# A change to a kernel

A Trainium2 kernel in Tile. Each change is traced through the code before it is run; then its result is given, and at the end why.

## The inputs

From the reference program:

~~~python
D_MODEL = 1024
BATCH = 1
SEQ = 512
DEPTH = 1
CHUNK = 64
CONV_WIDTH = D_MODEL // 2
CONV_GROUPS = 8
CONV_K = 3
ATTN_HEADS = 8
HEAD_DIM = 64
ATTN_WIDTH = ATTN_HEADS * HEAD_DIM
N_BRANCH = 2
Q_BLOCK = 128
FFN_HIDDEN = 2816
FFN_CONV_K = 3
EPS = 1e-6
IN_SPLITS = (CONV_WIDTH, CONV_WIDTH, CONV_WIDTH, ATTN_WIDTH, ATTN_WIDTH, ATTN_WIDTH, ATTN_HEADS, N_BRANCH * D_MODEL)
IN_WIDTH = sum(IN_SPLITS)
kernel_name = "hybrid_gated_conv_fox_convffn"
_drawn_inputs = setup_inputs
def setup_inputs(seed: int = 0) -> dict:
    key = jax.random.key(seed)
    ks = jax.random.split(key, 16)
    f32 = jnp.float32
    L = DEPTH
    x = jax.random.normal(ks[0], (BATCH, SEQ, D_MODEL), f32)
    norm_mix_g = 1.0 + 0.02 * jax.random.normal(ks[1], (L, D_MODEL), f32)
    w_in = jax.random.normal(ks[2], (L, D_MODEL, IN_WIDTH), f32) * D_MODEL ** -0.5
    b_f = 2.0 + 0.5 * jax.random.normal(ks[3], (L, ATTN_HEADS), f32)
    b_gate = 0.02 * jax.random.normal(ks[4], (L, N_BRANCH * D_MODEL), f32)
    conv_mix_w = jax.random.normal(ks[5], (L, CONV_K, CONV_WIDTH), f32) * CONV_K ** -0.5
    w_out_conv = jax.random.normal(ks[6], (L, CONV_WIDTH, D_MODEL), f32) * CONV_WIDTH ** -0.5
    w_out_attn = jax.random.normal(ks[7], (L, ATTN_WIDTH, D_MODEL), f32) * ATTN_WIDTH ** -0.5
    w_o = jax.random.normal(ks[8], (L, D_MODEL, D_MODEL), f32) * D_MODEL ** -0.5
    norm_ffn_g = 1.0 + 0.02 * jax.random.normal(ks[9], (L, D_MODEL), f32)
    w_up = jax.random.normal(ks[10], (L, D_MODEL, 2 * FFN_HIDDEN), f32) * D_MODEL ** -0.5
    conv_ffn_w = jax.random.normal(ks[11], (L, FFN_CONV_K, 2 * FFN_HIDDEN), f32) * FFN_CONV_K ** -0.5
    w_down = jax.random.normal(ks[12], (L, FFN_HIDDEN, D_MODEL), f32) * FFN_HIDDEN ** -0.5
    norm_f_g = 1.0 + 0.02 * jax.random.normal(ks[13], (D_MODEL,), f32)
    return {"x": x, "norm_mix_g": norm_mix_g, "w_in": w_in, "b_f": b_f, "b_gate": b_gate,
            "conv_mix_w": conv_mix_w, "w_out_conv": w_out_conv, "w_out_attn": w_out_attn,
            "w_o": w_o, "norm_ffn_g": norm_ffn_g, "w_up": w_up, "conv_ffn_w": conv_ffn_w,
            "w_down": w_down, "norm_f_g": norm_f_g}
def setup_inputs(seed=0):
    import zlib
    import numpy as np
    out = dict(_drawn_inputs(seed))
    spreads = {}
    factors = {'norm_mix_g': 2.673, 'b_gate': 8.0, 'norm_ffn_g': 11.562, 'norm_f_g': 7.506}
    for name, (base, spread) in spreads.items():
        noise = np.random.default_rng([zlib.crc32(name.encode()), seed]).standard_normal(out[name].shape)
        drawn = base * np.exp(spread * noise) if base else spread * noise
        out[name] = __import__('jax').numpy.asarray(drawn.astype(out[name].dtype))
    for name, factor in factors.items():
        out[name] = (out[name] * factor).astype(out[name].dtype)
    return out
~~~

## The kernel

This version passes the check below. Parts that the changes do not touch are left out, as marked.

~~~python
from contextlib import ExitStack
import concourse.bass as bass
import concourse.tile as tile
from concourse import mybir
from concourse.masks import make_identity
from concourse._compat import with_exitstack
F32 = mybir.dt.float32
F32R = mybir.dt.float32r
AF = mybir.ActivationFunctionType
ALU = mybir.AluOpType
P = 128
D = 1024
S = 512
KB = D // P
NT = S // P
H = 8
HD = 64
CW = 512
FFN = 2816
NP = FFN // P
EPS = 1e-6
AHEAD = 3
LOOK = 7
NRAW = {"raw": AHEAD + 1, "rf": 4, "rg": 2}
NWARM = 8
NPP = 4
NCT = 5
BIG = 1e30
PADL, PADR = 16, 120
QK = 48
G1, G2, GF, BG, CM, CF, BF = 0, 8, 16, 24, 40, 52, 184
ME, MO = 185, 186
NV = 187
VW = 4 * HD + H
VB = 4 * HD
VOFF = 64
PADW = {"h": 32, "l": 16}
PHASES = ((0, 12), (12, NP))
NG = 42
NF = 7
STEPS = (
# ... lines 42 to 46 left out
GJ = 0
GATES = tuple(((j, q), (j, q + 1)) for j in range(GJ, KB) for q in (0, 2))
CB = (1,)
CONV = tuple(((c, q), (c, q + 1)) for c in CB for q in (0, 2))
PLAIN = [(m, k) for m in (6, 7) for k in range(*PHASES[1])]
PCUTS = (0, 8, 12, 20)
SUP = ((1, 2, 5), (14, 17))
XF = (26, 0)
UPD = tuple(tuple(((j, q), (j, q + 1)) for j in js for q in (0, 2)) for js in SUP)
DOUBLES = CONV + GATES + UPD[0] + STEPS[0] + UPD[1] + STEPS[1]
NU = [len(CONV + GATES), len(CONV + GATES + UPD[0] + STEPS[0])]
ND = [NU[i] + len(UPD[i]) for i in range(2)]
GROUPS = {"gate": (2, 5, (0, 2, 5, 9, 13, 17, 21, 25, 29)), "up0": (2, 4, 1), "up1": (2, 4, 1), 0: (2, (0, 3, 14, 18, 22, 26), 1), 1: (2, 3, 1)}
@with_exitstack
def block_kernel(ctx, tc, xT, vecs, xv, win, wmix, wo, wup, wst, wdp, outT):
    nc = tc.nc
    PSUM = bass.MemoryType.PSUM
    cp = ctx.enter_context(tc.tile_pool(name="cp", bufs=1))
    wp = ctx.enter_context(tc.tile_pool(name="wp", bufs=2))
    ps = ctx.enter_context(tc.tile_pool(name="ps", bufs=1, space=PSUM))
    def keep(ins):
        return tc.keep_in_program_order(ins)
    def bank(i, name):
        return ps.tile([P, S], F32, tag=f"b{i}", name=name)
    def ring(*ids):
        st = [0]
        def f(name):
            st[0] += 1
            return bank(ids[(st[0] - 1) % len(ids)], name)
        return f
    vec = cp.tile([P, NV], F32, tag="vec", name="vec")
    def col(i):
        return vec[:, i : i + 1]
    ident = cp.tile([P, P], F32, tag="ident", name="ident")
    make_identity(nc, ident)
    ones = cp.tile([P, P], F32, tag="ones", name="ones")
    nc.vector.memset(ones, 1.0)
    onesr = cp.tile([P, P], F32R, tag="onesr", name="onesr")
    nc.vector.tensor_copy(onesr, ones)
    tbl = cp.tile([4 * H, 1], F32, tag="tbl", name="tbl")
# ... lines 87 to 90 left out
    def wi(i):
        return (f"in{i}", win[i], D)
# ... lines 93 to 98 left out
    def step_chunks(n):
        m = len(DOUBLES[n])
        return [(f"P{n}", wst[n, :, : 3 * m * P], 3 * m * P), (f"F{n}", n, 4 * m * P)]
# ... lines 102 to 111 left out
    k_mix = [c[0] for c in stream].index("mix0")
# ... lines 113 to 124 left out
    raws, parts, order = [], [], {}
    pools = {"raw": wp}
    later = []
    held = dict.fromkeys(NRAW, 0)
    def after_split():
        st = ExitStack()
        for ins in order.values():
            st.enter_context(tc.issue_after(ins))
        return st
    def tag_of(k):
        return "raw" if stream[k][0][0] != "F" or k < k_mix else "rf" if k >= ff0 else "rg"
    def load(upto):
        for k in range(len(raws), min(upto, len(stream) - 1) + 1):
            nm, src, ncol = stream[k]
            tag = tag_of(k)
            if held[tag] == NRAW[tag] or tag not in pools:
                return
            held[tag] += 1
            raw = pools[tag].tile([P, D], F32, tag=tag, name=f"raw_{nm}", bufs=NRAW[tag])
            keep(nc.sync.dma_start(raw[:, :ncol], made[src] if nm[0] == "F" else src))
            raws.append(raw[:, :ncol])
    dr = ctx.enter_context(tc.tile_pool(name="dr", bufs=1, space=bass.MemoryType.DRAM))
    made, todo_bg = {}, []
    def make_forms(n0, n1, key, start=0):
# ... lines 149 to 154 left out
        for g, (a, b) in enumerate(zip(cuts, cuts[1:])):
            m = len(DOUBLES[a]) * P
            f = dr.tile([P, b - a, 4 * m], F32, tag=f"f{a}", name=f"f{a}")
# ... lines 158 to 161 left out
            def put(dst, src):
                return lambda: keep(nc.sync.dma_start(dst, src))
            def add(dst, src):
                def f():
                    with tc.issue_after(make_forms.add) if make_forms.add is not None else ExitStack():
                        make_forms.add = keep(nc.gpsimd.dma_start(dst, src, accum_op=ALU.add)).ins
                return f
# ... lines 169 to 173 left out
    make_forms.slot = 0
    make_forms.add = None
    def slot():
        while todo_bg and todo_bg[0][0] <= make_forms.slot:
            todo_bg.pop(0)[1]()
        make_forms.slot += 1
    def run_later(k, us):
        n = 0
        while n < len(later):
            if later[n][0] <= k and later[n][1] <= us + 0.1:
                us -= later[n][1]
                with after_split():
                    later.pop(n)[3]()
            elif later[n][0] <= k:
                return
            else:
                n += 1
    def flush(banks=None):
        def wanted(w):
            return set(w[2]) & set(banks) if banks is not None else True
        while any(map(wanted, later)):
            n = next(n for n, w in enumerate(later) if banks is None or wanted(w) or w[0] < len(parts))
            with after_split():
                later.pop(n)[3]()
    def flush_only(tags):
        while n := [n for n, w in enumerate(later) if set(w[2]) & set(tags)]:
            with after_split():
                later.pop(n[0])[3]()
    def split(hl=None):
        k = len(parts)
        if k == len(stream):
            return
        nm, _, ncol = stream[k]
        load(k + LOOK)
        if hl is None:
            hl = []
            for x in "hl":
                if k == 0:
                    wp.tile([P, PADW[x]], F32, tag=f"pad{x}", name=f"pad_{x}")
                w0 = VOFF if k < KB else 0
                hl.append(wp.tile([P, D], F32R, tag=f"w{x}", name=f"w{x}_{nm}", bufs=2)[:, w0 : w0 + ncol])
        hi, lo = hl
        raw = raws[k]
        cuts = [(slice(0, ncol), raw)] if k else [(slice(VB, ncol), raw[0]), (slice(0, VB), raw[1])]
        if k == 1:
            keep(nc.vector.tensor_copy(hi, raw))
        elif k:
            ins = nc.scalar.activation(hi, raw, AF.Copy)
            order["hi"] = ins.ins
            if k < KB:
                keep(ins)
        for cs, r in cuts:
            if k == 0:
                keep(nc.vector.tensor_copy(hi[:, cs], r))
            ins = nc.vector.tensor_sub(lo[:, cs], r, hi.bitcast(F32)[:, cs])
            order["lo"] = ins.ins
            if k < KB:
                keep(ins)
        if k >= KB:
            held[tag_of(k)] -= 1
        parts.append((hi, lo))
        if any(("e",) in w[2] for w in later):
            run_later(k, {"u": 4.2, "P": 1.6, "F": 1.2}[nm[0]])
            return
        run_later(k, {"u": 1.7, "P": 1.6, "F": 0.75, "i": 3.0, "m": 3.0, "d": 0 if nm == "dp1" else 2.1}.get(nm[0], 3.5))
    def chunk(name, hl=None):
        k = chunk.n
        chunk.n += 1
        assert stream[k][0] == name
        if len(parts) == k:
            split(hl)
        return parts[k]
    chunk.n = 0
    def mm3(out, wh, wl, xh, xl, start, stop):
        n = out.shape[-1]
        cut = [slice(a, a + 2 * P) for a in range(0, n, 2 * P)] if n > 2 * P else [slice(0, n)]
        trio = ((wh, xh), (wl, xh), (wh, xl))
        for i, (w, x) in enumerate(trio):
            for c, cs in enumerate(cut):
                keep(nc.tensor.matmul(
                    out[:, cs], w, x[:, cs],
                    start=start and i == 0 and c == 0,
                    stop=stop and i == 2 and c == len(cut) - 1,
                ))
# ... lines 258 to 265 left out
        for (out, bk, wh, wl, xh, xl, opens, closes), x in todo:
# ... lines 267 to 272 left out
    ex = cp.tile([P, 2 * NT], F32, tag="ex", name="ex")
# ... lines 274 to 276 left out
    def rstd_col(sums, n, bc, name, root=False):
# ... lines 278 to 284 left out
        ms = cp.tile([P, NT], F32, tag="ms", name=f"ms_{name}", bufs=2)
        if root:
            nc.scalar.activation(ms[:, :n], pc[:, :n], AF.Sqrt, scale=1.0 / D, bias=eps)
            rc = cp.tile([P, NT], F32, tag="rc", name=f"rc_{name}", bufs=2)
# ... lines 289 to 291 left out
        rc = cp.tile([P, NT], F32, tag="rc", name=f"rc_{name}", bufs=2)
        nc.gpsimd.tensor_tensor(rc[:, :n], ms[:, :n], ex[:, :n], op=ALU.pow)
        return rc
    def rstd_bc(rc, n, bb, name):
        pb = bank(bb, f"pb_{name}")
        for t in range(n):
            keep(nc.tensor.matmul(
                pb[:, t * P : (t + 1) * P], rc[:, t : t + 1].to_broadcast([P, P]), ident,
                start=True, stop=True,
            ))
        return pb
    def rstd_diag(rc, dh, dl):
        for t in range(NT):
            cs = slice(t * P, (t + 1) * P)
            nc.scalar.activation(dh[:, cs], ident, AF.Copy, scale=rc[:, t : t + 1])
            nc.vector.scalar_tensor_tensor(
                dl[:, cs], ident, rc[:, t : t + 1], dh.bitcast(F32)[:, cs], op0=ALU.mult, op1=ALU.subtract
            )
    def rstd_rows(dh, dl, bb, name):
        pb = bank(bb, f"pb_{name}")
        for i, d in enumerate((dh, dl)):
            for cs in (slice(0, 2 * P), slice(2 * P, S)):
                keep(nc.tensor.matmul(
                    pb[:, cs], onesr, d[:, cs],
                    start=i == 0 and cs.start == 0, stop=i == 1 and cs.start > 0,
                ))
        return pb
    def rstd_sb(pb, name):
        rb = cp.tile([P, S], F32, tag="rb", name=f"rb_{name}")
        nc.scalar.activation(rb, pb, AF.Copy)
        return rb
    ab = ExitStack()
    abp = ab.enter_context(tc.tile_pool(name="abp", bufs=1))
    abp.tile([P, PADL], F32, tag="pad", name="pad_ab")
    xgh = abp.tile([P, KB, S], F32R, tag="xgh", name="xgh")
    xgl = abp.tile([P, KB, S], F32R, tag="xgl", name="xgl")
    oth = abp.tile([P, 4, S], F32R, tag="oth", name="oth")
    otl = abp.tile([P, 4, S], F32R, tag="otl", name="otl")
    ych = abp.tile([P, 4, S], F32R, tag="ych", name="ych")
    ycl = abp.tile([P, 4, S], F32R, tag="ycl", name="ycl")
    yg = ExitStack()
    yp = yg.enter_context(tc.tile_pool(name="yp", bufs=1))
    xt = yp.tile([P, KB, S], F32, tag="xt", name="xt")
    xp0 = ctx.enter_context(tc.tile_pool(name="xp0", bufs=1, side="right"))
    def x_tiles(name):
        t = xp0.tile([P, 2 * KB * S + PADR], F32R, tag="x1hl", name=name)
        h, l = t[:, : KB * S], t[:, KB * S :]
        return h.rearrange("p (a b) -> p a b", b=S), l, l[:, : KB * S].rearrange("p (a b) -> p a b", b=S)
    xvt = xp0.tile([P, 2 * KB * S + PADR], F32, tag="x1hl", name="xv")
    QPOS = (0, 2, 1, 3)
    KOFF = 4 * S + QK
    at = ExitStack()
    ap = at.enter_context(tc.tile_pool(name="ap", bufs=1, side="right"))
    def ct(name):
        return ap.tile([P, S], F32, tag="ct", name=name, bufs=NCT)
    strip = ap.tile([P, S], F32, tag="strip", name="strip")
# ... lines 348 to 357 left out
    v2 = ap.tile([P, NT, 4, 2, 2, HD], F32R, tag="v2", name="v2")
    def pair_of(t, a):
        return t[:, a : a + 2 * S].rearrange("p (a b) -> p a b", b=S)
    ssq = ct("ssq1")
    pa = [bank(t, f"pa{t}") for t in range(NT)]
    pb_ = [bank(4 + t, f"pb{t}") for t in range(NT // 2)]
    pb = [pb_[t // 2][:, (t % 2) * 4 * HD : (t % 2 + 1) * 4 * HD] for t in range(NT)]
    halves = [slice(0, S // 2), slice(S // 2, S)]
    XA, XV = KB + VW, 2 * S + H
# ... lines 367 to 381 left out
    def square_x(kb):
        if kb == 0:
            keep(nc.scalar.activation(ssq, xs[kb], AF.Square))
            return
        sq = ap.tile([P, S], F32, tag="pp", name=f"sq{kb}", bufs=NPP)
        keep(nc.scalar.activation(sq, xs[kb], AF.Square))
        keep(nc.vector.tensor_add(ssq, ssq, sq))
    xq = xt.rearrange("p (q b) (h c) -> p q (b h) c", b=2, h=2)
    def x_sum(q, i):
        b11, b12, b21, b22 = (xq[:, q : q + 2, i, :] for i in range(4))
        if i < 2:
            a, b = ((b11, b11), (b12, b22))[i]
            keep(nc.vector.tensor_sub(a, b, b12))
        else:
            a, b = ((b22, b11), (b21, b22))[i - 2]
            keep(nc.vector.scalar_tensor_tensor(a, b, -1.0, a, op0=ALU.mult, op1=ALU.subtract))
# ... lines 398 to 400 left out
    for kb in range(KB):
# ... lines 402 to 405 left out
        def x_hi():
            for cs in cuts:
                keep(nc.scalar.activation(xgh[:, kb, cs], x[:, cs], AF.Copy, scale=g1[:, kb : kb + 1]))
        if kb == 1:
            x_hi()
        wh, wl = chunk(f"v{kb}")
        if kb != 1:
            x_hi()
# ... lines 414 to 420 left out
        for i in scales[kb]:
            keep(nc.scalar.activation(xt[:, i, :], xs[i], AF.Copy, scale=g1[:, i : i + 1]))
        for i in {KB - 3: (0,), KB - 2: (1,), KB - 1: (2, 3)}.get(kb, ()):
            x_sum(0, i)
        def vmm(t, x, w, start, stop, parts=(0, 1)):
            xk = x[:, kb, t * P : (t + 1) * P]
            if 0 in parts:
                keep(nc.tensor.matmul(pa[t][:, :VW], xk, w[:, VB:], start=start, stop=stop))
            if 1 in parts:
                keep(nc.tensor.matmul(
                    pb[t], xk, w[:, :VB], start=start and t % 2 == 0, stop=stop and t % 2 == 1
                ))
# ... lines 433 to 448 left out
    def proj(idx, name, evac, bank, n=2):
        st = {}
        def part(i):
            if i == 0:
                st["w"] = chunk(f"in{idx}")
                st["p"] = bank(f"p_{name}")
            wh, wl = st["w"]
            for kb in range(KB * i // n, KB * (i + 1) // n):
                ks = slice(kb * P, (kb + 1) * P)
                mm3(st["p"], wh[:, ks], wl[:, ks], xgh[:, kb, :], xgl[:, kb, :], kb == 0, kb == KB - 1)
            if i == n - 1:
                while len(parts) < chunk.n + 2:
                    split()
                with after_split():
                    evac(st["p"])
        return [lambda i=i: part(i) for i in range(n)]
    xth, xtl_, xtl = x_tiles("xtq")
    QB = [xth[:, 2 * i : 2 * i + 2, :] for i in range(2)]
    KBt = [xth[:, 2 * i : 2 * i + 2, :] for i in (2, 3)]
    AUX = (HD, 0)
    for t in (*QB, *KBt):
        tf = t.bitcast(F32)
        nc.gpsimd.memset(tf[HD : HD + 4, 0, :], 1.0)
        nc.gpsimd.memset(tf[:HD, 1, :], 0.0)
        nc.gpsimd.memset(tf[:4, 1, :], 1.0)
    QT, KA = {}, {}
    def put_f(dst, f0, eng):
        eng.dma_start(dst.bitcast(F32), fr[f0 : f0 + H + 1 : H, :].bitcast(F32))
    def evac_qk(pr, isq):
        def f(p):
            nm = f"{'q' if isq else 'k'}{pr}"
            t = ct(f"t_{nm}")
            if isq:
                nc.vector.scalar_tensor_tensor(t, p, -(HD ** -0.5), rb1, op0=ALU.mult, op1=ALU.mult)
            else:
                nc.vector.tensor_mul(t, p, rb1)
            a = pair_of(xtl_, (pr % 2) * 2 * S + (0 if isq else KOFF))
            b = (QB if isq else KBt)[pr % 2]
            (QT if isq else KA)[pr] = a
            af = a.bitcast(F32)
            for e in range(2):
                own, other = slice(e * HD, (e + 1) * HD), slice((1 - e) * HD, (2 - e) * HD)
                second = (b[own, e, :], a[other, e, :])
                cp2, lo = second if isq else second[::-1]
                nc.scalar.activation(a[own, e, :], t[own, :], AF.Copy)
                nc.gpsimd.tensor_scalar(cp2, t[own, :], 1.0, 0.0, op0=ALU.mult, op1=ALU.add)
                nc.vector.tensor_sub(lo, t[own, :], af[own, e, :])
                f0 = 2 * pr + e + (2 * H if isq else 0)
                r = AUX[e] + (0 if isq else 2)
                put_f(b[r : r + 2, e, :], f0, nc.gpsimd if pr else nc.scalar if isq else nc.sync)
        return f
    def taps(u, z, w):
        nc.scalar.activation(u, z, AF.Copy, scale=col(w + 2))
        nc.vector.scalar_tensor_tensor(
            u[:, 1:], z[:, : S - 1], col(w + 1), u[:, 1:], op0=ALU.mult, op1=ALU.add
        )
        nc.vector.scalar_tensor_tensor(
            u[:, 2:], z[:, : S - 2], col(w), u[:, 2:], op0=ALU.mult, op1=ALU.add
        )
    cst, behind = {}, []
    def evac_cc(i):
        def f(p):
            cst[i] = ct(f"cc{i}")
            nc.vector.tensor_mul(cst[i], p, rb1)
        return f
    def evac_cin(i):
        def f(p):
            z, u = ct(f"z{i}"), ct(f"u{i}")
            nc.vector.tensor_mul(z, p, rb1)
            nc.gpsimd.tensor_mul(z, z, cst[i])
            cst[i] = u
            def u_rows():
                cst[i] = xt[:, CB.index(i // 2) * 2 + i % 2, :]
                nc.gpsimd.tensor_mul(cst[i], u, rb1)
            def tap():
                taps(u, z, CM + 3 * i)
                if i // 2 in CB:
                    behind.append(u_rows)
            behind.append(tap)
        return f
    def evac_cb(i):
        def f(p):
            y = ct(f"y{i}")
            nc.vector.tensor_mul(y, p, rb1)
            nc.gpsimd.tensor_mul(y, y, cst[i])
            behind.append(lambda: behind.append(lambda: split_y(i, y)))
        return f
    def split_y(i, y):
        nc.scalar.activation(ych[:, i, :], y, AF.Copy)
        nc.vector.tensor_sub(ycl[:, i, :], y, ych.bitcast(F32)[:, i, :])
    PT, PA = {}, {}
    KR = (HD + 4, P)
    def scores(pr, e, qb):
# ... lines 542 to 549 left out
        m = ap.tile([P, 4], F32, tag="m", name=f"m{pr}{e}{qb}", bufs=6)
# ... lines 551 to 553 left out
        pt = ap.tile([P, S], F32, tag="pp", name=f"pp{pr}{e}{qb}", bufs=NPP)
# ... lines 555 to 561 left out
    def transp(pr, e, qb):
        n = (qb + 1) * P
        half, r = qb // 2, qb % 2
        if r == 0:
            PT[pr, e, half] = [
                ap.tile([P, 2 * half + 2, 2 * P], F32R, tag=f"pt{x}{half}", name=f"pt{x}{pr}{e}{half}", bufs=2)
                for x in "hl"
            ]
        th, tl = PT[pr, e, half]
        pt = PA.pop((pr, e, qb))
        tp = bank_t(f"tp{pr}{e}{qb}")
        for kb in range(qb + 1):
            ks = slice(kb * P, (kb + 1) * P)
            keep(nc.tensor.transpose(tp[:, ks], pt[:, ks], ident))
        rs = slice(r * P, (r + 1) * P)
        src = tp[:, :n].rearrange("p (a b) -> p a b", b=P)
        nc.scalar.activation(th[:, : qb + 1, rs], src, AF.Copy)
        nc.vector.tensor_sub(tl[:, : qb + 1, rs], src, th.bitcast(F32)[:, : qb + 1, rs])
    def attend(pr, half):
        o = acc(f"o{pr}{half}")
        nk = 2 * half + 2
        for e in range(2):
            parts_ = PT.pop((pr, e, half))
            for i, x in enumerate(parts_):
                for kb in range(nk):
# ... lines 587 to 592 left out
        oc = ap.tile([P, 2 * P], F32, tag="oc", name=f"oc{pr}{half}")
# ... lines 594 to 598 left out
        hs = slice(half * 2 * P, (half + 1) * 2 * P)
        nc.scalar.activation(oth[:, pr, hs], oc, AF.Copy)
        nc.vector.tensor_sub(otl[:, pr, hs], oc, oth.bitcast(F32)[:, pr, hs])
    def run_slots(fs):
        for f in fs:
            slot()
            f()
    split()
    split()
    fr = ap.tile([4 * H, S], F32R, tag="fr", name="fr")
    zn = ap.tile([P, NT, 4, H], F32, tag="zn", name="zn")
# ... lines 610 to 614 left out
    z, e, o = (ap.tile([n, S], F32, tag="pp", name=nm, bufs=NPP) for nm in ("fz", "fe", "fo"))
    def forget():
        nc.scalar.activation(e, pz[:n, :], AF.Abs, bias=bf)
        nc.scalar.activation(e, e, AF.Exp, scale=-1.0)
        nc.scalar.activation(e, e, AF.Ln, bias=1.0)
        nc.scalar.activation(tbl, e[:, :1], AF.Exp)
        keep(nc.vector.tensor_scalar(z, pz[:n, :], bf, 0.0, op0=ALU.add, op1=ALU.min))
        x_sum(2, 2)
        keep(nc.vector.tensor_sub(z, z, e))
        x_sum(2, 3)
        nc.gpsimd.memset(o, 1.0)
        nc.vector.tensor_tensor_scan(e, o, z, 0.0, op0=ALU.mult, op1=ALU.add)
    def forget_rows():
        hi = ap.tile([n, S], F32R, tag="ct", name="fh", bufs=NCT)
        nc.scalar.activation(hi, e, AF.Copy)
        nc.vector.tensor_sub(e, e, hi.bitcast(F32))
        nc.vector.tensor_scalar_mul(e, e, mo)
        nc.vector.scalar_tensor_tensor(fr, hi.bitcast(F32), me, e, op0=ALU.mult, op1=ALU.add)
    def evac_v(g, t):
        p = (pa, pb)[g][t]
        src = p[:, : 4 * HD].rearrange("p (a b c) -> p a b c", a=2, b=2)
        pr = slice(2 * g, 2 * g + 2)
        for e in range(2):
            nc.scalar.activation(v2[:, t, pr, e, e, :], src[:, :, e, :], AF.Copy, scale=rc1[:, t : t + 1])
            nc.vector.scalar_tensor_tensor(
                v2[:, t, pr, e, 1 - e, :], src[:, :, e, :], rc1[:, t : t + 1],
                v2.bitcast(F32)[:, t, pr, e, e, :], op0=ALU.mult, op1=ALU.subtract,
            )
# ... lines 643 to 648 left out
    for i in (0, 1):
        x_sum(2, i)
    st = []
    f0, f1 = proj(12, "q0", st.append, ring(7))
    slot()
    f0()
# ... lines 655 to 658 left out
    for t in range(NT):
        keep(nc.tensor.transpose(
            pz[: 4 * H, t * P : (t + 1) * P], zn[:, t].rearrange("p a b -> p (a b)"), ident
        ))
    with after_split():
        forget()
    run_slots(proj(16, "k0", st.append, ring(6)))
    with after_split():
        forget_rows()
        evac_qk(0, True)(st[0])
        evac_qk(0, False)(st[1])
    run_slots(proj(13, "q1", evac_qk(1, True), ring(5)))
    run_slots(proj(17, "k1", evac_qk(1, False), ring(1)))
    acc, bank_s, bank_t = ring(0, 1, 7), ring(2, 3, 4), ring(5, 6)
    xqh, xql = (t.rearrange("p (q b) (h c) -> p q (b h) c", b=2, h=2) for t in (xth, xtl))
    halves_of = "p (h c) -> p h c"
    PROD = (
# ... lines 676 to 678 left out
    def split_next():
        if len(parts) == chunk.n and stream[chunk.n][0] not in ("dp1", "dp2"):
            split()
    open_ = {}
    def seven(doubles, n0, sets, operand, done=None, of="q", tick=False):
        todo, wants = [], {}
        for n, d in enumerate(doubles):
            for kind in "PF":
                prods = []
                for s_, (i, q) in enumerate(d):
                    for f, g, b, h in PROD:
                        if (f < 3) == (kind == "P"):
                            wants.setdefault(f"{kind}{n0 + n}", []).append((of, q))
                            c = 3 * s_ + f if f < 3 else s_ + len(d) * (f - 3)
                            prods.append((c, i, operand(q, g), b, h))
                todo.append((f"{kind}{n0 + n}", prods))
        users = [{(i, b) for _, i, _, b, _ in prods} for _, prods in todo]
        for n, (name, prods) in enumerate(todo):
            if tick and name[0] == "P":
                slot()
            wh, wl = chunk(name)
            flush(wants[name])
            before = set().union(*users[:n])
            after = set().union(*users[n + 1 :])
            out = []
            for c, i, (xh, xl), b, h in prods:
                if i not in open_:
                    flush(sets[i])
                    open_[i] = [bank(x, f"dn{n0}{i}{x}") for x in sets[i]]
                cs = slice(c * P, (c + 1) * P)
                out.append((
                    open_[i][b][:, th[h]], (i, b), wh[:, cs], wl[:, cs], xh, xl,
                    (i, b) not in before, (i, b) not in after,
                ))
            passes(out, len(out))
            if name[0] == "F":
                for i in sorted({i for _, i, *_ in prods}):
                    if (i, 0) not in after:
                        done(i, open_.pop(i), sets[i])
            split_next()
    def mt(name):
        mt.n += 1
        return xt[:, (mt.n - 1) % KB, :]
    mt.n = 2 * len(CB)
    def x_split(q):
        def f():
            p = QPOS[q]
            nc.scalar.activation(xqh[:, p], xq[:, q], AF.Copy)
            nc.vector.tensor_sub(xql[:, p], xq[:, q], xqh.bitcast(F32)[:, p])
        return f
    def gate_form(q, g):
        if g < 3:
            kb, hs = (2 * q, 2 * q + 1, 2 * q + 1)[g], th[(0, 0, 1)[g]]
            return xgh[:, kb, hs], xgl[:, kb, hs]
        i = (0, 3, 1, 2)[g - 3]
        return xqh[:, QPOS[q], i], xql[:, QPOS[q], i]
    def gate_pair(j, gs, conv=False):
        def done(i, banks, ids):
            p23, p45, p16, p7 = banks[0], banks[1], banks[2], banks[3][:, th[0]]
            t = {}
            def z1():
                t["z"] = mt(f"gz{j}")
                nc.scalar.activation(t["z"][:, th[0]], p16[:, th[0]], AF.Copy)
                nc.vector.tensor_add(t["z"][:, th[1]], p16[:, th[1]], t["z"][:, th[0]])
            def m1():
                gs.append(mt(f"ga{j}"))
                nc.vector.tensor_add(gs[0], p23, t["z"])
            def u3():
                t["u"] = mt(f"gu{j}")[:, : 2 * P]
                nc.vector.tensor_add(t["u"], p7, t["z"][:, th[1]])
                nc.vector.tensor_add(gs[0][:, th[1]], p45[:, th[1]], gs[0][:, th[1]])
            def m2():
                gs.append(mt(f"gb{j}"))
                nc.vector.tensor_add(
                    gs[1].rearrange(halves_of, h=2), p45.rearrange(halves_of, h=2),
                    t["u"].unsqueeze(1).to_broadcast([P, 2, 2 * P]),
                )
            def fin(n):
                def y():
                    nc.vector.scalar_tensor_tensor(
                        gs[n], gs[n], (1.0, -1.0)[n], cst[2 * j + n], op0=ALU.mult, op1=ALU.mult
                    )
                    split_y(2 * j + n, gs[n])
                def f():
                    g = gs[n]
                    nc.vector.tensor_mul(g, g, rb1)
                    nc.scalar.activation(g, g, AF.Sigmoid, bias=col(BG + 8 * n + j), scale=(1.0, -1.0)[n])
                return y if conv else f
            for f, us, x in ((z1, 0.42, 2), (m1, 0.7, 0), (u3, 0.85, 3), (m2, 0.7, 1), (fin(0), 1.4 if conv else 0.7, None), (fin(1), 1.4 if conv else 0.7, None)):
                later.append((0, us, (("y", j),) if x is None else (ids[x],), f))
        return done
    GSETS = (7, 5, 2, 6)
    CSETS = ((3, 4, 0, 1),)
    fill = []
    for idx in late:
        kind, i = divmod(idx, 4)
        ev = (evac_cb(i), evac_cc(i), evac_cin(i), evac_qk(i, True), evac_qk(i, False))[kind]
        fill += proj(idx, f"in{idx}", ev, acc, KB)
    nf = len(fill)
    units = [(pr, e, qb) for pr in range(4) for hf in range(2) for qb in (2 * hf, 2 * hf + 1) for e in range(2)]
    LT, LA = 3, 5
    XS = (26, 29, 34, 36)
    n = len(units)
    for i in range(n + LA):
        due, behind[:] = behind[:], []
        slot()
        if i in XS:
            flush_only([("q", x) for x in range(4)])
            with after_split():
                x_split(XS.index(i))()
        if i < n:
            scores(*units[i])
        if i == n + 2:
            nc.scalar.activation(tbl, scores.sum[: 4 * H], AF.Sigmoid)
        while len(fill) * (n + LA - 1) > nf * max(n + LA - 2 - i, 0):
            fill.pop(0)()
        if 0 <= i - LT < n:
            transp(*units[i - LT])
        for f in due:
            with after_split():
                f()
        if 0 <= i - LA < n:
            pr, e, qb = units[i - LA]
            if e == 1 and qb % 2 == 1:
                attend(pr, qb // 2)
    while behind:
        with after_split():
            behind.pop(0)()
    assert not fill
    at.close()
    acc = ring(0, 1, 3, 4)
    xp = ctx.enter_context(tc.tile_pool(name="xp", bufs=1, side="right"))
    x1 = xp.tile([P, KB, S], F32, tag="x1", name="x1")
    hg = ExitStack()
    hp = hg.enter_context(tc.tile_pool(name="hp", bufs=1, side="right"))
    mh = hp.tile([P, KB, S], F32R, tag="mh", name="mh")
    ml = hp.tile([P, KB, S], F32R, tag="ml", name="ml")
    for i in range(2):
        hp.tile([P, S], F32, tag="sq", name=f"sq2_{i}_", bufs=2)
    mg = ExitStack()
    mp = mg.enter_context(tc.tile_pool(name="mp", bufs=1, side="right"))
    pools["rg"] = mp
    make_forms(NU[0], ND[0], "up0")
    for n, c in enumerate(CB):
        seven(CONV[2 * n : 2 * n + 2], 2 * n, {c: CSETS[n]}, gate_form, done=gate_pair(c, [], True))
    for j in range(KB):
        for _ in range(3):
            slot()
        if j in (4, 6):
            keep(nc.gpsimd.dma_start(x1[:, 2 * j - 8 : 2 * j - 4, :], xT[:, 2 * j - 8 : 2 * j - 4, :]))
        gs = []
        seven(GATES[2 * j : 2 * j + 2], len(CONV) + 2 * j, {j: GSETS}, gate_form, done=gate_pair(j, gs))
        wh, wl = chunk(f"mix{j}")
        if j == 0:
            flush([("y", c) for c in CB])
        yc, ya = acc(f"yc{j}"), acc(f"ya{j}")
        for pp, hh, ll, o in ((yc, ych, ycl, 0), (ya, oth, otl, 4)):
            for k in range(4):
                ks = slice((o + k) * P, (o + k + 1) * P)
                mm3(pp, wh[:, ks], wl[:, ks], hh[:, k, :], ll[:, k, :], k == 0, k == 3)
        split_next()
        flush()
        a, b = gs
        nc.vector.tensor_mul(a, a, yc)
        nc.vector.tensor_mul(b, b, ya)
        nc.gpsimd.tensor_add(a, a, b)
        nc.scalar.activation(mh[:, j, :], a, AF.Copy)
# ... lines 846 to 850 left out
    gx = ctx.enter_context(tc.tile_pool(name="gx", bufs=1))
    gx.tile([P, PADL], F32, tag="pad", name="pad_g")
    gh = gx.tile([P, NG, 2 * P], F32R, tag="gh", name="gh")
    gl = gx.tile([P, NG, 2 * P], F32R, tag="gl", name="gl")
    x1h, _, x1l = x_tiles("x1hl")
    acc = ring(0, 1, 5, 6, 3, 4, 2, 7)
    ssq2 = xp.tile([P, S], F32, tag="ssq", name="ssq2")
    def square_into(ssq, x, first, pool, name):
        if first:
            nc.scalar.activation(ssq, x, AF.Square)
        else:
            sq = pool.tile([P, S], F32, tag="sq", name=name, bufs=2)
            nc.scalar.activation(sq, x, AF.Square)
            nc.gpsimd.tensor_add(ssq, ssq, sq)
    def lead(names, xh, xl, mid=None, late=None):
        w = [chunk(n) for n in names]
        p = [acc(f"p_{n}") for n in names]
        def part(i, kbs):
            for kb in kbs:
                ks = slice(kb * P, (kb + 1) * P)
                mm3(p[i], w[i][0][:, ks], w[i][1][:, ks], xh[:, kb, :], xl[:, kb, :], kb == 0, kb == KB - 1)
        part(0, range(KB - 1))
        if mid is not None:
            mid()
        part(1, range(4))
        part(0, (KB - 1,))
        part(1, range(4, KB))
        if late is not None:
            late()
        return p
    def block(name, xh, xl, lead=False):
        wh, wl = chunk(name)
        q = acc(f"p_{name}")
        for kb in range(KB):
            ks = slice(kb * P, (kb + 1) * P)
# ... lines 886 to 894 left out
    ys = dr.tile([4, P, 4, 2 * P], F32, tag="ys", name="ys")
    def up_forms(q, ph):
        y = (gx if ph or q % 2 else hp).tile([P, 4, 2 * P], F32, tag="y", name=f"y{ph}{q}")
        b11, b12, b21, b22 = (y[:, i, :] for i in range(4))
        fs = slice(XF[ph] + 4 * q, XF[ph] + 4 * q + 4)
        def scale():
            for b in range(2):
                kb = 2 * q + b
                nc.scalar.activation(
                    y[:, 2 * b : 2 * b + 2, :], x1[:, kb, :].rearrange(halves_of, h=2), AF.Copy, scale=col(G2 + kb)
                )
            nc.vector.tensor_sub(b11, b11, b12)
            nc.vector.tensor_sub(b12, b22, b12)
        def sums():
            nc.vector.scalar_tensor_tensor(b22, b11, -1.0, b22, op0=ALU.mult, op1=ALU.subtract)
            nc.vector.scalar_tensor_tensor(b21, b22, -1.0, b21, op0=ALU.mult, op1=ALU.subtract)
        def parts_of():
            nc.scalar.activation(gh[:, fs, :], y, AF.Copy)
            if not ph:
                keep(nc.scalar.dma_start(ys[q], y))
            nc.vector.tensor_sub(gl[:, fs, :], y, gh.bitcast(F32)[:, fs, :])
            if ph and q < 3:
                up_forms(q + 1, ph)
        if ph:
            keep(nc.sync.dma_start(y, ys[q]))
            due = [c[0] for c in stream].index(f"F{ND[0] + len(STEPS[0]) - 2}") + q
            later.append((due, 0.85, (("x", q),), parts_of))
            return
        for f, us in ((scale, 0.85), (sums, 0.85), (parts_of, 1.25)):
            later.append((0, us, (("x", q),), f))
    def up_form(ph, q, g):
        if g < 3:
            kb, hs = (2 * q, 2 * q + 1, 2 * q + 1)[g], th[(0, 0, 1)[g]]
            return x1h[:, kb, hs], x1l[:, kb, hs]
        n = XF[ph] + 4 * q + (0, 3, 1, 2)[g - 3]
        return gh[:, n, :], gl[:, n, :]
    po = None
    make_forms(ND[0], ND[0] + len(STEPS[0]), 0)
    make_forms(NU[1], ND[1], "up1", 20)
# ... lines 934 to 948 left out
    fp = ctx.enter_context(tc.tile_pool(name="fp", bufs=1))
    pools["rf"] = fp
    def turns(*ids):
        st = list(ids)
        def f(name):
            f.last = st.pop(0)
            flush((f.last,))
            return bank(f.last, name)
        return f
    acc = turns(0, 1, *(2, 3, 4, 5) * 2, 6, 7, 0, 1, 2, 3, 4, 5)
    USETS = dict.fromkeys(SUP[1], (2, 3, 4, 5)) | {1: (2, 3, 4, 5), 2: (6, 7, 0, 1), 5: (6, 7, 0, 1)}
    ssq3 = xp.tile([P, S], F32, tag="ssq", name="ssq3")
    def place(ph, q):
        return (16, 24, 32, 0, 8)[q - PHASES[1][0] // 2] if ph else q * NF
    def up(j, ph, rb2, pu=None):
        uu = []
        def tap(i, z):
            u = fp.tile([P, S], F32, tag="fu", name=f"fu{j}{i}", bufs=3)
            taps(u, z, CF + 3 * (2 * j + i))
            uu.append(u)
        if j in SUP[ph]:
            c = 2 * SUP[ph].index(j)
            slot()
            seven(
                UPD[ph][c : c + 2], NU[ph] + c, {j: USETS[j]}, lambda q, g: up_form(ph, q, g), of="x",
                done=lambda i, banks, ids: merge(ph, j, banks, ids, rb2, tap, uu),
            )
            slot()
            return
        evacs = []
        for i in range(2):
            slot()
            p = pu[i] if pu else block(f"up{2 * j + i}", x1h, x1l, True)
            if i and j + 1 == PHASES[ph][1]:
                split_next()
                split()
                flush_only((("e",),))
            z = [None]
            def mul(i=i, p=p, z=z):
                z[0] = fp.tile([P, S], F32, tag="fz", name=f"fz{j}{i}", bufs=4)
                nc.vector.tensor_mul(z[0], p, rb2)
            evac = [(0.7, mul), (1.4, lambda i=i, z=z: tap(i, z[0]))]
            if i:
                evac.append((0, lambda: glu(ph, j, uu)))
            if any(("e",) in w[2] for w in later):
                later.extend((0, us, (("e",), acc.last) if x == 0 else (("e",),), f) for x, (us, f) in enumerate(evac))
            else:
                for _, f in evac:
                    f()
    def merge(ph, j, banks, ids, rb2, tap, uu):
        p23, p45, p16, p7 = banks[0], banks[1], banks[2], banks[3][:, th[0]]
        t, gs = {}, []
        def tile_of(nm):
            return fp.tile([P, S], F32, tag="fz", name=f"{nm}{j}", bufs=4)
        def z1():
            t["z"] = tile_of("uz")
            nc.scalar.activation(t["z"][:, th[0]], p16[:, th[0]], AF.Copy)
            nc.vector.tensor_add(t["z"][:, th[1]], p16[:, th[1]], t["z"][:, th[0]])
        def m1():
            gs.append(tile_of("ua"))
            nc.vector.tensor_add(gs[0], p23, t["z"])
        def u3():
            t["u"] = tile_of("uu")[:, : 2 * P]
            nc.vector.tensor_add(t["u"], p7, t["z"][:, th[1]])
            nc.vector.tensor_add(gs[0][:, th[1]], p45[:, th[1]], gs[0][:, th[1]])
        def m2():
            gs.append(tile_of("ub"))
            nc.vector.tensor_add(
                gs[1].rearrange(halves_of, h=2), p45.rearrange(halves_of, h=2),
                t["u"].unsqueeze(1).to_broadcast([P, 2, 2 * P]),
            )
        def fin(n):
            def f():
                g = gs[n]
                nc.vector.scalar_tensor_tensor(g, g, (1.0, -1.0)[n], rb2, op0=ALU.mult, op1=ALU.mult)
            return f
        ev = ("e",)
        for f, us, x in (
            (z1, 0.42, 2), (m1, 0.7, 0), (u3, 0.85, 3), (m2, 0.7, 1),
            (fin(0), 0.7, None), (lambda: tap(0, gs[0]), 1.4, None),
            (fin(1), 0.7, None), (lambda: tap(1, gs[1]), 1.4, None),
            (lambda: glu(ph, j, uu), 0, None),
        ):
            later.append((0, us, (ev,) if x is None else (ev, ids[x]), f))
    def glu(ph, j, uu):
        a, b = uu
        q, k = j // 2, len(parts) - 1
        g0 = place(ph, q)
        with tc.issue_after(order["hi"]) if j + 1 == PHASES[ph][1] else ExitStack():
            nc.scalar.activation(a, a, AF.Silu)
        if j % 2 == 0:
            ge = glu.even = fp.tile([P, 2, 2 * P], F32, tag="ge", name=f"ge{q}", bufs=2)
# ... lines 1041 to 1043 left out
        def sums():
            flush_only([("q", x) for x in range(q)])
            go = fp.tile([P, 6, 2 * P], F32, tag="gr", name=f"go{q}")
            def mul(eng):
                return eng.tensor_mul(go[:, 0:2, :], a.rearrange(halves_of, h=2), b.rearrange(halves_of, h=2))
            if j + 1 < PHASES[ph][1]:
                keep(mul(nc.vector if ph and j + 1 in SUP[ph] else nc.gpsimd))
            else:
                later.append((k + 3, 0.7, (("q", q),), lambda: mul(nc.vector)))
            b11, b12 = ge[:, 0, :], ge[:, 1, :]
            b21, b22, t1, t2, t3, t4 = (go[:, i, :] for i in range(6))
            def t13():
                nc.vector.tensor_sub(t1, b11, b12)
                nc.vector.tensor_sub(t3, b22, b12)
            def t24():
                nc.vector.scalar_tensor_tensor(t2, t1, -1.0, b22, op0=ALU.mult, op1=ALU.subtract)
                nc.vector.scalar_tensor_tensor(t4, t2, -1.0, b21, op0=ALU.mult, op1=ALU.subtract)
            def hl(src, gs):
                def f():
                    nc.scalar.activation(gh[:, gs, :], src, AF.Copy)
                    nc.vector.tensor_sub(gl[:, gs, :], src, gh.bitcast(F32)[:, gs, :])
                return f
            d = (2, 3, 4) if j + 1 < PHASES[ph][1] else (4, 5, 6)
            w = [(d[0], 0.85, t13), (d[0], 0.85, t24), (d[1], 0.7, hl(ge[:, : 1 + ph, :], slice(g0, g0 + 1 + NF * ph, NF)))]
            w += [(d[x > 0 and 2 or 1], 0.7, hl(go[:, x : x + 2, :], slice(g0 + 1 + x, g0 + 3 + x))) for x in (0, 4, 2)]
            at = next((x for x, i in enumerate(later) if ("e",) in i[2]), len(later))
            later[at:at] = [(k + n, us, (("q", q),), f) for n, us, f in w]
            if j == NP - 1:
                src = gh.bitcast(F32)[: 4 * H, g0 + 1, :1]
                later.append((k + 10, 0, (), lambda: nc.scalar.activation(tbl, src, AF.Sqrt, scale=0.0, bias=eps[: 4 * H])))
        if ph and j - 2 in SUP[ph]:
            later.insert(0, (k + 1, 0, (("q", q),), sums))
        else:
            sums()
    def combine(ph, i, banks, ids):
        m1, m2 = x1[:, 2 * i, :], x1[:, 2 * i + 1, :]
        p23, p45, p16, p7 = banks[0], banks[1], banks[2], banks[3][:, th[0]]
        t = {}
        def z1():
            t["z"] = fp.tile([P, S], F32, tag="fz", name=f"cz{ph}{i}", bufs=4)
            nc.scalar.activation(t["z"][:, th[0]], p16[:, th[0]], AF.Copy)
            nc.vector.tensor_add(t["z"][:, th[1]], p16[:, th[1]], t["z"][:, th[0]])
        def a1():
            nc.vector.tensor_add(m1, p23, m1)
        def u3():
            t["u"] = fp.tile([P, S], F32, tag="fz", name=f"cu{ph}{i}", bufs=4)[:, : 2 * P]
            nc.vector.tensor_add(t["u"], p7, t["z"][:, th[1]])
            nc.vector.tensor_add(m1[:, th[1]], p45[:, th[1]], m1[:, th[1]])
        def a2():
            nc.vector.tensor_sub(m2, m2, p45)
        def a3():
            nc.vector.tensor_add(m1, m1, t["z"])
        def a4():
            m2h = m2.rearrange(halves_of, h=2)
            nc.vector.tensor_sub(m2h, m2h, t["u"].unsqueeze(1).to_broadcast([P, 2, 2 * P]))
        for f, us, x in ((z1, 0.42, 2), (a1, 0.7, 0), (u3, 0.85, 3), (a2, 0.7, 1), (a3, 0.7, None), (a4, 0.7, None)):
# ... lines 1100 to 1104 left out
    def final_square(m):
        y = x1[:, m, :]
        if final_square.first:
            final_square.first = False
            nc.scalar.activation(ssq3, y, AF.Square)
        else:
            sq = fp.tile([P, S], F32, tag="fu", name=f"sq3_{m}", bufs=3)
            nc.scalar.activation(sq, y, AF.Square)
            nc.vector.tensor_add(ssq3, ssq3, sq)
        nc.scalar.activation(y, y, AF.Copy, scale=col(GF + m))
    final_square.first = True
    X, Y = (6, 7, 0, 1), (2, 3, 4, 5)
# ... lines 1117 to 1124 left out
                def mid():
                    nrm["d"] = [t[:, 0:2, :].rearrange("p a b -> p (a b)") for t in (gh, gl)]
                    rstd_diag(rstd_col([ssq2], NT, 6, "n2"), *nrm["d"])
                def late():
                    nrm["b"] = rstd_sb(rstd_rows(*nrm["d"], 7, "n2"), "n2")
# ... lines 1130 to 1140 left out
    where = {}
    def fetch(c, hl=None):
        a, b = PCUTS[c], PCUTS[c + 1]
        w = chunk(f"dp{c}", hl)
        for n, mk in enumerate(PLAIN[a:b]):
            where[mk] = [x[:, n * P : (n + 1) * P] for x in w]
    SLOT = ((0, NF), (1, 2))
    FIN_OUT = (
# ... lines 1149 to 1152 left out
    def plain(m, t, ks, p, opens, closes):
        for k in ks:
            wh, wl = where[m, k]
            g = place(1, k // 2) + SLOT[k % 2][t]
            mm3(p, wh, wl, gh[:, g, :], gl[:, g, :], opens and k == kall[0], closes and k == kall[-1])
    m6 = KB - 2
    fetch(0)
    wx = fp.tile([P, 6, 2 * P], F32R, tag="gr", name="wx").rearrange("p a b -> p (a b)")
# ... lines 1161 to 1165 left out
    def plain7(m, t, ks):
        plain(m6 + m, t, ks, pd[t][m], m == 0 or t == 1, m == 1 or t == 1)
    identr = fp.tile([P, P], F32R, tag="identr", name="identr")
    nc.scalar.activation(identr, ident, AF.Copy)
    y_last = x1[:, KB - 1, halves[1]]
    yhl = fp.tile([P, 2, 2 * P], F32R, tag="fz", name="yhl", bufs=4)
    nc.scalar.activation(yhl[:, 0, :], y_last, AF.Copy)
    nc.vector.tensor_sub(yhl[:, 1, :], y_last, yhl.bitcast(F32)[:, 0, :])
    def fin_sum(t, m):
        y = x1[:, m6 + m, halves[t]]
        if t == m == 1:
            sq = fp.tile([P, S], F32, tag="fu", name=f"sq3_{m}{t}", bufs=3)[:, : S // 2]
            nc.scalar.activation(sq, pd[t][m], AF.Square)
            nc.scalar.activation(y, pd[t][m], AF.Copy, scale=col(GF + m6 + m))
            return sq
        nc.vector.tensor_add(y, pd[t][m], y)
        sq = fp.tile([P, S], F32, tag="fu", name=f"sq3_{m}{t}", bufs=3)[:, : S // 2]
        nc.scalar.activation(sq, y, AF.Square)
        nc.scalar.activation(y, y, AF.Copy, scale=col(GF + m6 + m))
        return sq
    def fin_add(t, sqs):
        s_ = ssq3[:, halves[t]]
        nc.vector.tensor_add(s_, s_, sqs[0])
        if t == 0:
            nc.vector.tensor_add(s_, s_, sqs[1])
    def fin_col(t, sqs):
        s_ = ssq3[:, halves[t]]
        return rstd_col([s_, *sqs], 2, 3 + t, f"n3{t}", root=True)
    def fin_out(t, rc):
        hs = halves[t]
        pb = rstd_bc(rc, 2, (1, 5)[t], f"n3{t}")[:, : S // 2]
        if t:
            rbs = cp.tile([P, S], F32, tag="rb", name="rbs")[:, : S // 2]
            nc.scalar.activation(rbs, rstd_bc(rc, 2, 3, "n3c")[:, : S // 2], AF.Copy)
        for g, (a, b, eng) in enumerate(FIN_OUT[t]):
            tag, bufs = (("fz", 4), ("fu", 3))[g % 2]
            y = x1[:, a:b, hs]
            if b - a <= 2:
                y = fp.tile([P, S], F32, tag=tag, name=f"y{t}{a}", bufs=bufs)[:, : (b - a) * S // 2]
# ... lines 1205 to 1210 left out
    def warm_on(n):
        for i in range(n):
            keep(nc.tensor.matmul(warm_to, gh[:, i, :P], gl[:, i, :], start=True, stop=True))
# ... lines 1214 to 1230 left out
_INS = ["xT", "vecs", "xv", "win", "wmix", "wo", "wup", "wst", "wdp"]
_OUTS = [((P, 2, KB, S // 2), "float32")]
# ... lines 1233 to 1236 left out
    def cols(v):
        return v.reshape(-1, P).T
    def taps(w):
        return w.reshape(3, -1, P).transpose(2, 1, 0)
    def blocks(w):
        k, n = w.shape
        return w.reshape(k // P, P, n // P, P).transpose(2, 1, 0, 3).reshape(n // P, P, k)
# ... lines 1244 to 1278 left out
        def pick(*which):
            return [w4[2 * i + m, :, 2 * q + k] for i, q in d for m, k in which]
# ... lines 1281 to 1298 left out
def kernel(**inputs):
# ... lines 1300 to 1307 left out
    for name in _INS:
        a = _np.ascontiguousarray(laid[name])
        arrays[f"in_{name}_dram"] = a
        args.append(nc.dram_tensor(f"in_{name}_dram", a.shape, _mybir.dt.from_np(a.dtype), kind="ExternalInput").ap())
    for i, (shape, dtype) in enumerate(_OUTS):
        dt = _mybir.dt.from_np(_np.dtype(dtype))
        args.append(nc.dram_tensor(f"out_{i}_dram", shape, dt, kind="ExternalOutput").ap())
# ... lines 1315 to 1320 left out
~~~

## The check

Each version is built for the chip and then run in the instruction-level simulator with its race detector on. The run must end, and the outputs must be finite and agree with the reference within bounds. A version can fail by a data race, a semaphore race, a deadlock, NaN or inf, wrong values, a read of memory that it has not written, or a refusal by the build. The simulator fills memory that was never written with NaN and refuses most reads of bytes that still belong to an earlier tile. Tile gives a tile its slot at its first write; tiles of one tag take their slots in the order in which the code first writes them, while other ready work may be reordered; a deadlock over slots is found when the kernel is built. The race detector takes semaphore waits and drains, with what follows from them, as order. Queue order serves between TensorE's matmuls and transposes, except in the row-tile case below; on another engine it does not order a compute instruction's write after an earlier compute instruction's read, whatever the distance. It also counts as data races, when nothing orders them, two engines on one PSUM bank and 32-partition quadrant, reads included; two matmuls from different row tiles of one tiling mode into one bank and quadrant; and two Pool instructions in which different Q7 cores both read or both write the same 16 partitions, the cores being counted from each operand's start partition. A wait on an engine's compute instruction covers its earlier compute instructions. Most reads of SBUF or PSUM bytes last written under another tensor's name are refused, padding included.

## Change 1, to the kernel above

~~~diff
--- before.py
+++ after.py
@@ -457,11 +457,17 @@
                 ks = slice(kb * P, (kb + 1) * P)
                 mm3(st["p"], wh[:, ks], wl[:, ks], xgh[:, kb, :], xgl[:, kb, :], kb == 0, kb == KB - 1)
             if i == n - 1:
-                while len(parts) < chunk.n + 2:
-                    split()
-                with after_split():
-                    evac(st["p"])
+                def end():
+                    while len(parts) < chunk.n + 2:
+                        split()
+                    with after_split():
+                        evac(st["p"])
+                if proj.tail is None:
+                    end()
+                else:
+                    proj.tail.append(end)
         return [lambda i=i: part(i) for i in range(n)]
+    proj.tail = None
     xth, xtl_, xtl = x_tiles("xtq")
     QB = [xth[:, 2 * i : 2 * i + 2, :] for i in range(2)]
     KBt = [xth[:, 2 * i : 2 * i + 2, :] for i in (2, 3)]
@@ -513,7 +519,7 @@
         return f
     def evac_cin(i):
         def f(p):
-            z, u = ct(f"z{i}"), ct(f"u{i}")
+            z, u = (ct(f"z{i}"), ct(f"u{i}")) if i < 3 else (xt[:, 2, :], xt[:, 3, :])
             nc.vector.tensor_mul(z, p, rb1)
             nc.gpsimd.tensor_mul(z, z, cst[i])
             cst[i] = u
@@ -523,8 +529,11 @@
             def tap():
                 taps(u, z, CM + 3 * i)
                 if i // 2 in CB:
-                    behind.append(u_rows)
-            behind.append(tap)
+                    u_rows() if i == 3 else behind.append(u_rows)
+            if i < 3:
+                behind.append(tap)
+            else:
+                later.append((k_mix - 8, 1.5, (("u", i),), tap))
         return f
     def evac_cb(i):
         def f(p):
@@ -764,11 +773,11 @@
                     nc.vector.tensor_mul(g, g, rb1)
                     nc.scalar.activation(g, g, AF.Sigmoid, bias=col(BG + 8 * n + j), scale=(1.0, -1.0)[n])
                 return y if conv else f
-            for f, us, x in ((z1, 0.42, 2), (m1, 0.7, 0), (u3, 0.85, 3), (m2, 0.7, 1), (fin(0), 1.4 if conv else 0.7, None), (fin(1), 1.4 if conv else 0.7, None)):
+            for f, us, x in ((z1, 0.42, 2), (m1, 0.7, 0), (u3, 0.85, 3), (m2, 0.7, 1), (fin(0), 0.75 if conv else 0.7, None), (fin(1), 0.75 if conv else 0.7, None)):
                 later.append((0, us, (("y", j),) if x is None else (ids[x],), f))
         return done
-    GSETS = (7, 5, 2, 6)
-    CSETS = ((3, 4, 0, 1),)
+    GSETS = (0, 1, 6, 7)
+    CSETS = ((3, 4, 2, 5),)
     fill = []
     for idx in late:
         kind, i = divmod(idx, 4)
@@ -779,6 +788,7 @@
     LT, LA = 3, 5
     XS = (26, 29, 34, 36)
     n = len(units)
+    proj.tail = []
     for i in range(n + LA):
         due, behind[:] = behind[:], []
         slot()
@@ -794,6 +804,8 @@
             fill.pop(0)()
         if 0 <= i - LT < n:
             transp(*units[i - LT])
+        while proj.tail:
+            proj.tail.pop(0)()
         for f in due:
             with after_split():
                 f()
@@ -806,7 +818,7 @@
             behind.pop(0)()
     assert not fill
     at.close()
-    acc = ring(0, 1, 3, 4)
+    acc = ring(2, 3, 4, 5)
     xp = ctx.enter_context(tc.tile_pool(name="xp", bufs=1, side="right"))
     x1 = xp.tile([P, KB, S], F32, tag="x1", name="x1")
     hg = ExitStack()
@@ -829,10 +841,10 @@
         gs = []
         seven(GATES[2 * j : 2 * j + 2], len(CONV) + 2 * j, {j: GSETS}, gate_form, done=gate_pair(j, gs))
         wh, wl = chunk(f"mix{j}")
-        if j == 0:
-            flush([("y", c) for c in CB])
         yc, ya = acc(f"yc{j}"), acc(f"ya{j}")
-        for pp, hh, ll, o in ((yc, ych, ycl, 0), (ya, oth, otl, 4)):
+        for pp, hh, ll, o in ((ya, oth, otl, 4), (yc, ych, ycl, 0)):
+            if j == o == 0:
+                flush([("y", c) for c in CB])
             for k in range(4):
                 ks = slice((o + k) * P, (o + k + 1) * P)
                 mm3(pp, wh[:, ks], wl[:, ks], hh[:, k, :], ll[:, k, :], k == 0, k == 3)
~~~

### Trace

1. The hunks, in order.
- `proj`: split-ahead and `evac` move into `end()`, queued on `proj.tail` when that is a list. Touches the `wh`/`wl` slots, `acc` banks 0, 1, 7 and the `ct` tag.
- `evac_cin`, i = 3: `z`, `u` become `xt[:, 2, :]`, `xt[:, 3, :]`.
- `tap`, i = 3: `u_rows()` runs inline; `tap` goes to `later` with due `k_mix - 8`, cost 1.5, tag `("u", 3)`.
- `gate_pair`: the cost of conv `fin` drops from 1.4 to 0.75.
- `GSETS` = (0, 1, 6, 7), `CSETS` = ((3, 4, 2, 5),).
- `proj.tail = []`, drained after `transp` on each trip.
- Gate-loop `acc` = ring(2, 3, 4, 5).
- `ya` before `yc`; the `("y", c)` flush moves to just before `yc` at j = 0.

2. Deferred `end()`. A projection has KB = 8 parts. Can the next projection's part 0 run before the previous `end()`? On a trip that pops part 7 of A and part 0 of B, B's `chunk` raises `chunk.n` to k+2, and A's `end()` then splits until `len(parts)` = k+4. Tags `wh`/`wl` have bufs=2, so chunk k+3 waits for chunk k+1 (B), whose remaining matmuls come later. `evac` is held by `after_split()` behind that split on ScalarE and VectorE. B's matmuls need only B's bank and weights, already split. The passing code has the same shape: after part 7 of chunk k it splits k+2, and with `len(parts) < chunk.n + 2`, `chunk.n` = k+1, parts reach index k+2, which waits on chunk k, already finished. The new case is one chunk deeper. A cycle needs a TensorE instruction ahead of B's last matmul that waits on ScalarE or VectorE work queued behind that split; `transp` and `scores` do need ScalarE and VectorE work. The rate of pops is nf/36 per trip, and `late` is left out, so whether a boundary falls inside one trip cannot be counted exactly. This stays open as a possible build deadlock.

3. Count for step 2. Chunks 0 to 19 by `divmod(idx, 4)`; 12, 13, 16, 17 run earlier; cb 2 and 3 go through CONV. That leaves cb0, cb1, cc0-3, cin0-3, q2, q3, k2, k3: 14 projections if all are in `late`, nf = 112. After trip i the pops total ceil(112·(i+1)/36): 4, 7, 10, 13, 16, 19, 22, 25. Trip 2 goes from 7 to 10 and so pops part 7 of the first projection and parts 0, 1 of the second. The deeper case does occur. There `end()` asks for split k+3 into the slot of chunk k+1 with only two of eight parts traced. Tile traces statically, and the later parts read the tile objects in `st["w"]`; the release waits for all of them. The scheduler places the split only when a slot is free, and `evac` of A follows through the `issue_after` edge. `evac` A therefore waits for all of B's matmuls. Those are in `keep` order on TensorE behind `scores`, `transp` and `attend` of later trips. `scores` work is not under `after_split`, but `attend` takes `acc` banks (0, 1, 7), and one taken between may need A's bank, released only by `evac` A.

4. Correction by `stream` length: `split()` may also be limited, since in the passing code chunk k+2 is split at A's end, and in the new code `chunk(f"in{idx}")` for B finds its parts present. The deeper split stands. Bank order: A takes slot s, B s+1, an `attend` s+2, and the next request returns to A's bank. `attend` fires when unit i−5 has e = 1 and odd qb: i = 8, 12, 16, …, one per four trips, while B lasts about 2.6 trips. At most one `attend` falls within B, so A's bank is next asked for by C, after B. No bank cycle there. A second route is a consumer of A inside B's span: `scores` for pr 2 starts at trip 16 and looks up `QT[2]`; that depends on the order of `late`, left out.

5. `xt[:, 2]`, `xt[:, 3]` as `z`, `u`. `xt` holds the x sums, viewed as `xq[:, q]` = rows 2q, 2q+1. Rows 2, 3 are q = 1, read by `x_split(1)` at trip `XS[1]` = 29. The passing `u_rows` writes `xt[:, 0]` (i = 2) and `xt[:, 1]` (i = 3), after `x_split(0)` at 26. The last projection ends at trip 35, where the condition has `max(35 - i, 0)` = 0. If cin3 is last or next to last (pop 104 at trip 33), it lies after 29 and the overwrite is harmless; Tile orders it after the read. Rows 2, 3 are next handed out by `mt`, with `mt.n` = 2: first call returns row 2, second row 3.

6. When does the deferred `tap` run against `mt`? CONV's `done` appends z1, m1, u3, m2, fin to `later` behind `tap`. `z1` writes `mt` row 2, which is `z`. If `tap` runs first, all is well. Stream before mix0: P0, F0, P1, F1 (CONV), P2, F2, P3, F3 (gate 0): `k_mix - 8` is P0, if no chunk lies between. `run_later(k, us)` has 1.6 for "P" and 0.75 for "F"; `tap` needs 1.5 ≤ us + 0.1.

7. Which splits remain after `tap` is queued? The last `end()` splits before `evac`: with cin3 last, `chunk.n` = index of P0, parts reach P0 and F0, or were reached earlier. Then `tap` is appended. In `seven`: `chunk(P0)`, `split_next` no-op; `chunk(F0)`, then `split_next` finds `len(parts) == chunk.n` and splits P1, with us = 1.6. Due k_mix−8 ≤ k_mix−6, cost 1.5: `tap` runs there, before `done` at F1. `flush(wants)` asks for `("q", …)` tags only and `flush(sets[i])` for banks, neither picks it earlier. That split occurs after `at.close()`; `tap` uses only `xt`, `vec`, `rb1`, which the gates also read later, so no closed pool is touched. `u_rows` writes row 1 from row 3 on GpSimd, SBUF only. Then `z1` and `m1` overwrite rows 2, 3 after those reads, ordered by Tile on tile `xt`.

8. Banks. CONV uses 3, 4, 2, 5; gate 0 opens 0, 1, 6, 7, disjoint. `yc0`, `ya0` take banks 2, 3, which conv `z1` (ids[2] = 2) and `m1` (ids[0] = 3) must read first. The removed flush used to precede `acc`, yet tiles of one tag get slots at first write. Four splits follow CONV's `done`: P2 (1.6: z1, m1), F2 (0.75: u3, 0.85 ≤ 0.85 up to rounding; 0.75 + 0.1 = 0.85), P3, F3. z1 and m1 are traced at P2, before `ya0`. j = 1 takes 4, 5, after the `flush()`.

9. `mt` rows: conv 2-5, gate 0 gets 6, 7, 0, 1. Rows 0, 1 hold `cst[2]`, `cst[3]`, read by conv `fin`. Budgets: P3 runs m2 and fin(0) (0.7, then 0.75 ≤ 1.0), F3 runs fin(1). If u3 slips, fin(1) runs at the mix0 split, still ahead of gate entries in list order, since `run_later` returns at the first item that does not fit. Closed.

10. Weighing. No fault is certain from the printed lines. The riskiest access is `z1` writing `xt[:, 2]` against `tap`, closed by the P1 split with `"P": 1.6`. The open item is the deeper split of steps 2-4, where no cycle was shown. The forecast is a pass, with a build deadlock as the main alternative.

Verdict before the run: it passes the check (chance of passing: 66 in 100).

### Result

The version deadlocked.

~~~text
DeadlockException: Deadlock detected!
Tile wh_in9_1478 (needed by I-1480, InstActivation from kernel.py::221) is waiting for a slot of tag 'wh' of pool 'wp' (bufs=2); all of that tag's slots are held by wh_in15_1326, wh_in19_1332.
Tile raw_in7_1694 (needed by I-1695, InstDMACopy from kernel.py::144) is waiting for a slot of tag 'raw' of pool 'wp' (bufs=4); all of that tag's slots are held by raw_in10_1476, raw_in1_1324, raw_in6_1330, raw_in9_1103.
Tile o10_1520 (needed by I-1521, InstMatmult from kernel.py::598) is waiting for a slot of tag 'b0' of pool 'ps' (bufs=1); all of that tag's slots are held by p_in5_1311.
If the tiles on a line above must be live at the same time, raise bufs= for their tag or give some of them another tag.
  line 1327, in kernel: with _tile.TileContext(nc) as tc:
~~~

## Trying a fix

The message's first line has `wh_in9` waiting while `wh_in15` and `wh_in19` hold both slots; its third has `o10` waiting for bank 0, held by `p_in5`. `end()` reads `chunk.n` only after `transp`. With the likely 14 projections, trip 15 pops `in5`'s last part and two parts of `in15`, so `in5`'s `end()` also splits `in9`, into `in15`'s slot. `evac` of `in5` queues behind that split. `in15`'s last parts come at trip 17, after `o10` at trip 16 in TensorE order, and `o10` needs `in5`'s evacuation. Step 4 missed `o01`: bank requests run `in5` 0, `o01` 1, `in15` 7, `o10` 0. The raw line follows from the stalled split. The repair must fix the split bound when the projection ends; extra `wh` buffers would cost SBUF.

~~~diff
--- before.py
+++ after.py
@@ -458,6 +458,6 @@
                 mm3(st["p"], wh[:, ks], wl[:, ks], xgh[:, kb, :], xgl[:, kb, :], kb == 0, kb == KB - 1)
             if i == n - 1:
-                def end():
-                    while len(parts) < chunk.n + 2:
+                def end(upto=chunk.n + 2):
+                    while len(parts) < upto:
                         split()
                     with after_split():
~~~

The default is evaluated at the last part, before the next projection raises `chunk.n`. `in5` then splits only up to `in19`, into its own finished slot, and its evacuation precedes `o10`. The `wh`, `wl` and raw counts return to those of the passing kernel, and the deferral stays. The remaining risk is a fault hidden behind the build failure: the late `tap` on `xt` rows 2 and 3, or the new bank sets. Steps 6 to 9 argue against both. Chance of passing: 85 in 100.

The patched version passed the check.

The run confirms that binding the bound at the last part removes the deadlock; the patched version was not run on a chip. It cures the fault: the weights split at `in5`'s end no longer need the slot of a projection still under way. The deferral stays, and the one-chunk-deeper split is given up. The count of 14 projections, the place of `in5` among them and the trip numbers rest on the left-out `late`; the tiles and banks in the message agree with them. No run tested the other hunks alone.

## Why change 1 failed

A slot is released only after its last use, so a split that holds back an `evac` may reuse only a slot whose remaining matmuls do not wait on that `evac`, directly or through the TensorE order. The rule comes from the code and the message. Before change 1 these lines ran inline, so the deepest split needed only the slot of the projection just finished.

On a chip. The build stops while the instructions are being ordered, so no program exists and nothing reaches a chip.

The trace in hindsight. Steps 2 and 3 found the deeper split and the `evac` held behind it. Step 4 ruled the cycle out wrongly: "A takes slot s, B s+1, an `attend` s+2, and the next request returns to A's bank", then "No bank cycle there." It counted only the `attend` within B and left out one that falls within A.

`attend` draws from the same `ring(0, 1, 7)` at trips 8, 12, 16 and so on. With nf = 112, A and B together span about 5.1 trips, so two can fall inside. The check that step 4 needed was to continue step 3's pop totals to trip 17 and list every request to the ring.

Step 10's forecast of a pass inherits this error. The `xt` and bank changes of steps 5 to 9 remain in the patched version, which passed.

To carry over. When a block is deferred into a closure, check every counter it reads (here `chunk.n`) at the moment it runs. If that deepens a prefetch into a tag with few slots, run the bank ring through all trips, counting every user of the ring from the opening of the held bank.
